# A change to a kernel

A Trainium2 kernel in Tile. Each change is traced through the code before it is run; then its result is given, and at the end why.

## The inputs

From the reference program:

~~~python
D_MODEL = 1024
BATCH = 1
SEQ = 256
DEPTH = 2
GRID_W = 64
CTX_LEN = 256
MLSTM_HEADS = 4
MLSTM_HEAD_DIM = D_MODEL // MLSTM_HEADS
D_MLSTM = MLSTM_HEADS * MLSTM_HEAD_DIM
MLSTM_CHUNK = 64
QK_CONV = 5
N_GATES = 2 * 2 * MLSTM_HEADS
FOURIER_GROUPS = 4
D_FOURIER = D_MODEL
FOURIER_GROUP_DIM = D_FOURIER // FOURIER_GROUPS
D_CONV = D_MODEL
DW_KERNEL = 31
D_FF = 2816
N_BRANCH = 3
D_BRANCH = D_MODEL
ALPHA = (2 * DEPTH) ** 0.25
BETA = (8 * DEPTH) ** -0.25
LN_EPS = 1e-5
IN_SIZES = (D_MLSTM, D_MLSTM, D_MLSTM, N_GATES, D_MLSTM, D_FOURIER, D_CONV, D_CONV, N_BRANCH * D_MODEL)
N_IN = sum(IN_SIZES)
N_QKVG = 3 * D_MLSTM + N_GATES
kernel_name = "hybrid_mlstm_fnet_conformer_prefix_dit"
_drawn_inputs = setup_inputs
def setup_inputs(seed: int = 0) -> dict:
    key = jax.random.key(seed)
    ks = jax.random.split(key, 24)
    nrm = lambda k, s: jax.random.normal(k, s, dtype=jnp.float32)
    i_bias = 0.1 * nrm(ks[10], (DEPTH, 2, 1, MLSTM_HEADS))
    f_bias = jnp.linspace(3.0, 6.0, MLSTM_HEADS, dtype=jnp.float32) + 0.1 * nrm(ks[11], (DEPTH, 2, 1, MLSTM_HEADS))
    return {
        "x": nrm(ks[0], (BATCH, SEQ, D_MODEL)),
        "c": nrm(ks[1], (BATCH, D_MODEL)),
        "ctx": nrm(ks[2], (BATCH, CTX_LEN, D_MODEL)),
        "c_ctx": nrm(ks[3], (D_MODEL,)),
        "w_ada": nrm(ks[4], (DEPTH, D_MODEL, 9 * D_MODEL)) * (0.5 * D_MODEL ** -0.5),
        "b_ada": 0.02 * nrm(ks[5], (DEPTH, 9 * D_MODEL)),
        "ln_g": 1.0 + 0.02 * nrm(ks[6], (DEPTH, 3, D_MODEL)),
        "ln_b": 0.02 * nrm(ks[7], (DEPTH, 3, D_MODEL)),
        "ffn_w1": nrm(ks[8], (DEPTH, 2, D_MODEL, D_FF)) * D_MODEL ** -0.5,
        "ffn_w3": nrm(ks[9], (DEPTH, 2, D_MODEL, D_FF)) * D_MODEL ** -0.5,
        "ffn_w2": nrm(ks[12], (DEPTH, 2, D_FF, D_MODEL)) * (D_FF ** -0.5 * BETA),
        "w_in": nrm(ks[13], (DEPTH, D_MODEL, N_IN)) * D_MODEL ** -0.5,
        "b_gates": jnp.concatenate([i_bias, f_bias], axis=2).reshape(DEPTH, N_GATES),
        "qk_conv_w": nrm(ks[14], (DEPTH, QK_CONV, 2 * D_MLSTM)) * QK_CONV ** -0.5,
        "mh_norm_g": 1.0 + 0.02 * nrm(ks[15], (DEPTH, D_MLSTM)),
        "dw_w": nrm(ks[16], (DEPTH, DW_KERNEL, D_CONV)) * DW_KERNEL ** -0.5,
        "dw_b": 0.02 * nrm(ks[17], (DEPTH, D_CONV)),
        "conv_norm_g": 1.0 + 0.02 * nrm(ks[18], (DEPTH, D_CONV)),
        "conv_norm_b": 0.02 * nrm(ks[19], (DEPTH, D_CONV)),
        "w_branch": nrm(ks[20], (DEPTH, N_BRANCH, D_BRANCH, D_MODEL)) * D_BRANCH ** -0.5,
        "w_out": nrm(ks[21], (DEPTH, D_MODEL, D_MODEL)) * (D_MODEL ** -0.5 * BETA),
    }
def setup_inputs(seed=0):
    import zlib
    import numpy as np
    out = dict(_drawn_inputs(seed))
    spreads = {}
    factors = {'ctx': 2.706,
     'c_ctx': 3.442,
     'b_ada': 5.534,
     'mh_norm_g': 49.999,
     'dw_b': 8.0,
     'conv_norm_g': 38.649,
     'conv_norm_b': 36.773}
    for name, (base, spread) in spreads.items():
        noise = np.random.default_rng([zlib.crc32(name.encode()), seed]).standard_normal(out[name].shape)
        drawn = base * np.exp(spread * noise) if base else spread * noise
        out[name] = jnp.asarray(drawn.astype(out[name].dtype))
    for name, factor in factors.items():
        out[name] = (out[name] * factor).astype(out[name].dtype)
    return out
~~~

## The kernel

This version passes the check below. Parts that the changes do not touch are left out, as marked.

~~~python
import math
from contextlib import ExitStack
import numpy as np
import concourse.bass as bass
from concourse import mybir
F32 = mybir.dt.float32
F32R = mybir.dt.float32r
AF = mybir.ActivationFunctionType
ALU = mybir.AluOpType
PSUM = bass.MemoryType.PSUM
L = 2
P = 128
D = 1024
KT = 8
TX = 256
NH = 4
DH = 256
FF = 2816
FT = 22
GROUPS = [range(0, 6), range(6, 14), range(14, 22)]
QKC = 5
DWC = 31
ALPHA = (2 * L) ** 0.25
EPS = 1e-5
GRID_W = 64
C_ADA = 0
C_LNG = 72
C_LNB = 96
C_QK = 120
C_MH = 200
C_DW = 208
C_DWB = 456
C_CNG = 464
C_CNB = 472
C_BG = 480
NPC = 481
T_Q, T_K, T_O, T_F, T_CV, T_CG, T_MG = 0, 8, 16, 24, 32, 40, 48
NST = 72
XR = slice(0, TX)
CR = slice(TX, 2 * TX)
def hybrid_kernel(tc, x, ctx, pos, cc, wada, pcol, w1, w3, w2a, w2b, wst, wv, wg, wbr, wout, dfc, dft, idn, lnrow, out):
    nc = tc.nc
    es = ExitStack()
    cst = es.enter_context(tc.tile_pool(name="cst", bufs=1))
    wp = es.enter_context(tc.tile_pool(name="wp", bufs=4))
    sp = es.enter_context(tc.tile_pool(name="sp", bufs=1))
    sm = es.enter_context(tc.tile_pool(name="sm", bufs=1))
    mmp = es.enter_context(tc.tile_pool(name="mmp", bufs=4, space=PSUM))
    atp = es.enter_context(tc.tile_pool(name="atp", bufs=4, space=PSUM))
    drp = es.enter_context(tc.tile_pool(name="drp", bufs=1, space=bass.MemoryType.DRAM))
    cnt = [0]
    def nm(s):
        cnt[0] += 1
        return f"{s}_{cnt[0]}"
    def slot(name, w=512, dt=F32):
        return sp.tile([P, 516], dt, tag="S", bufs=NS, name=nm(name))[:, :w]
    def pair(name, T):
        if T <= 256:
            t = slot(name, 512, F32R)
            return t[:, 0:T], t[:, 256:256 + T]
        return slot(name + "H", T, F32R), slot(name + "L", T, F32R)
    def aslot(name, w=512, dt=F32):
        return sp.tile([P, 516], dt, tag="A", bufs=NA, name=nm(name))[:, :w]
    def apair(name, T):
        if T <= 256:
            t = aslot(name, 512, F32R)
            return t[:, 0:T], t[:, 256:256 + T]
        return aslot(name + "H", T, F32R), aslot(name + "L", T, F32R)
    def own(name, bufs, w=512, full=512):
        return sp.tile([P, full], F32, tag=name, bufs=bufs, name=nm(name))[:, :w]
    def small(name, w, bufs=1):
        return sm.tile([P, w], F32, tag=name, bufs=bufs, name=nm(name))
    def bank(pool, name):
        return pool.tile([P, 512], F32, tag="ps", name=nm(name))
    act = nc.scalar.activation
    V = nc.vector
    PE = nc.tensor
    ident = cst.tile([P, P], F32, name="ident")
    nc.sync.dma_start(out=ident, in_=idn)
    sc = cst.tile([P, KT, 32], F32, name="sc")
    cct = cst.tile([P, KT, 2], F32, name="cct")
    nc.sync.dma_start(out=cct, in_=cc)
    pc = cst.tile([P, L, NPC], F32, name="pc")
    pw = aslot("pw", 272).rearrange("p (k c) -> p k c", k=4)
    onem = cst.tile([P, P], F32, name="onem")
    nc.gpsimd.memset(onem, 1.0 / D)
    ones = cst.tile([P, TX], F32, name="ones")
    nc.gpsimd.memset(ones, 1.0)
    mhalf = cst.tile([P, 8], F32, name="mhalf")
    nc.gpsimd.memset(mhalf, -0.5)
    nc.gpsimd.memset(sc, 0.0)
    act(sc[:, :, 0:2], cct, AF.Silu)
    pick = cst.tile([P, 2, 32], F32, name="pick")
    nc.gpsimd.memset(pick, 0.0)
    for s in range(2):
        nc.gpsimd.memset(pick[:, s, s:s + 1], 1.0)
    RT = cst.tile([P, 512], F32, name="RT")
    RM = cst.tile([P, 512], F32, name="RM")
    RMh = cst.tile([P, 512], F32R, name="RMh")
    RMl = cst.tile([P, 512], F32R, name="RMl")
    identr = cst.tile([P, P], F32R, name="identr")
    V.tensor_copy(identr, ident)
    me = cst.tile([P, 2], F32, name="me")
    nc.gpsimd.memset(RT, 0.0)
    nc.gpsimd.memset(RM, 0.0)
    nc.gpsimd.memset(me, 0.0)
    ada = [cst.tile([P, 9, 2, KT], F32, name=f"ada{l}") for l in range(L)]
    mod = [cst.tile([P, 3, 2, 2, KT], F32, name=f"mod{l}") for l in range(L)]
    lng = cst.tile([P, L, 2, 24], F32, name="lng")
    qkw = cst.tile([P, L, 80], F32, name="qkw")
    dww = cst.tile([P, L, 256], F32, name="dww")
    mhg = cst.tile([P, L, KT], F32, name="mhg")
    def col(l, c):
        return pc[:, l, c:c + 1]
    def prep_params():
        for l in range(L):
            V.tensor_scalar(lng[:, l, 0, :], pc[:, l, C_LNG:C_LNG + 24], ALPHA, None, op0=ALU.mult)
            V.tensor_scalar(lng[:, l, 1, :], pc[:, l, C_LNB:C_LNB + 24], ALPHA, None, op0=ALU.mult)
            V.tensor_copy(qkw[:, l, 0:40], pc[:, l, C_QK:C_QK + 40])
            V.tensor_scalar(qkw[:, l, 40:80], pc[:, l, C_QK + 40:C_QK + 80], DH ** -0.5, None, op0=ALU.mult)
            V.tensor_scalar(dww[:, l, 0:248], pc[:, l, C_DW:C_DW + 248], 0.5, None, op0=ALU.mult)
            V.tensor_scalar(mhg[:, l, :], pc[:, l, C_MH:C_MH + 8], 0.5, None, op0=ALU.mult)
    queue = []
    busy = [False]
    def bg(n):
        if busy[0]:
            return
        busy[0] = True
        while n > 0 and queue:
            try:
                next(queue[0])
                n -= 1
            except StopIteration:
                queue.pop(0)
        busy[0] = False
    def flush():
        while queue:
            bg(1)
    rate = [0.0]
    debt = [0.0]
    def tick():
        debt[0] += rate[0]
        n = int(debt[0])
        debt[0] -= n
        bg(n)
    def wchunk(src, w=1024):
        tick()
        with tc.high_priority(offset=PRE):
            raw = wp.tile([P, 1024], F32, tag="raw", bufs=NR, name=nm("raw"))[:, :w]
            nc.sync.dma_start(out=raw, in_=src)
            hi = wp.tile([P, 1024], F32R, tag="hi", bufs=NW, name=nm("whi"))[:, :w]
            lo = wp.tile([P, 1024], F32R, tag="lo", bufs=NW, name=nm("wlo"))[:, :w]
            act(hi, raw, AF.Copy)
            V.tensor_tensor(lo, raw, hi.bitcast(F32), op=ALU.subtract)
        return hi, lo
    def split_into(h, l, src):
        act(h, src, AF.Copy)
        V.tensor_tensor(l, src, h.bitcast(F32), op=ALU.subtract)
    def mm3(ps, W, X, ks, cs, first=True, last=True):
        n = len(ks)
        for i, kt in enumerate(ks):
            wh = W[0][:, i * P:(i + 1) * P]
            wl = W[1][:, i * P:(i + 1) * P]
            xh, xl = X[kt][0][:, cs], X[kt][1][:, cs]
            PE.matmul(ps, wh, xh, start=first and i == 0, stop=False)
            PE.matmul(ps, wh, xl, start=False, stop=False)
            PE.matmul(ps, wl, xh, start=False, stop=last and i == n - 1)
    def proj(tiles, X, nk, T, halves):
        parts = [XR, CR] if halves and T == 512 else [slice(0, T)]
        for r in parts:
            for ps, W, *x_only in tiles:
                if r == XR or not any(x_only):
                    mm3(ps[:, r], W, X, range(nk), r)
    def streams(T):
        return [(0, XR)] if T == TX else [(0, XR), (1, CR)]
    def ada_job(l, v):
        ss = range(1 if l == L - 1 and v > 4 else 2)
        for half in range(2):
            accs = [own("acc", 2) for _ in ss]
            for kt in range(0, KT, 2):
                raw = wp.tile([P, 1024], F32, tag="raw", bufs=NR, name=nm("araw"))
                nc.sync.dma_start(out=raw.rearrange("p (k c) -> p k c", k=2),
                                  in_=wada[l, kt * P:(kt + 2) * P, v * D + 512 * half:v * D + 512 * half + 512]
                                  .rearrange("(k p) c -> p k c", k=2))
                for k in range(2):
                    w = raw[:, 512 * k:512 * k + 512]
                    for s in ss:
                        c = sc[:, kt + k, s:s + 1]
                        if kt + k == 0:
                            V.tensor_scalar(accs[s], w, c, None, op0=ALU.mult)
                        else:
                            V.scalar_tensor_tensor(accs[s], w, c, accs[s], op0=ALU.mult, op1=ALU.add)
                yield
            ps = bank(atp, "adaps")
            for s in ss:
                for j in range(4):
                    PE.matmul(ps[32 * j:32 * j + 32, 0:P], pick[:, s, :], accs[s][:, j * P:(j + 1) * P],
                              start=s == 0, stop=s == ss[-1])
            rows = own("adar", 1, P, P)
            act(rows, ps[:, 0:P], AF.Copy)
            pt = bank(atp, "adat")
            PE.transpose(pt[:, 0:P], rows, ident)
            view = pt[:, 0:P].rearrange("p (j q) -> p j q", j=4)
# ... lines 204 to 208 left out
        if kind == 2 and sub != 1:
            V.tensor_scalar(ada[l][:, v, 0:len(ss), :], ada[l][:, v, 0:len(ss), :], 0.5, None, op0=ALU.mult)
        if kind == 1:
            for s in ss:
                sh, scl = ada[l][:, v - 1, s, :], ada[l][:, v, s, :]
                A, B = mod[l][:, sub, 0, s, :], mod[l][:, sub, 1, s, :]
                pl, ps_ = (l, sub - 1) if sub else (l - 1, 2)
                g = pc[:, pl, C_LNG + 8 * ps_:C_LNG + 8 * ps_ + 8]
                b = pc[:, pl, C_LNB + 8 * ps_:C_LNB + 8 * ps_ + 8]
# ... lines 218 to 223 left out
    def need(l, *vs):
        while any((l, v) not in ready_ada for v in vs):
            bg(1)
    def modcol(l, sub, which, s, dt):
        need(l, 3 * sub, 3 * sub + 1)
        return mod[l][:, sub, which, s, dt:dt + 1]
    def gatecol(l, sub, s, dt):
        need(l, 3 * sub + 2)
        return ada[l][:, 3 * sub + 2, s, dt:dt + 1]
    class Norm:
        def __init__(self):
            self.acc = {}
            self.rest = {0: [], 1: []}
        def add(self, s, y, late=False):
            if late:
                q = own("sq", 2, 256, 256)
# ... lines 240 to 251 left out
            V.tensor_tensor(a[:, 256:512], a[:, 256:512], q, op=ALU.add)
        def token_stats(self, s, pool=atp, center=None):
            ps = bank(pool, "lnps")
            for j in range(4):
# ... lines 256 to 270 left out
        def stats(self, s):
            rr = self.token_stats(s)
            pb = bank(atp, "lnb")
            for j in range(4):
                PE.matmul(pb[:, j * P:(j + 1) * P], rr[:, j:j + 1].to_broadcast([P, P]), ident, start=True, stop=True)
            bc = own("lnbc", 2)
            act(bc, pb, AF.Copy)
            return bc
    def norm_tile(bc, y):
        V.tensor_tensor(y, y, bc[:, 0:256], op=ALU.mult)
        V.tensor_tensor(y, y, bc[:, 256:512], op=ALU.add)
    def new_operand(T):
        return [pair("op", T) for _ in range(KT)]
    def modulate(src, U, dt, l, sub, s, r):
        u = own("u", 3, 256, 256)
        act(u, src, AF.Identity, scale=modcol(l, sub, 0, s, dt), bias=modcol(l, sub, 1, s, dt))
        split_into(U[dt][0][:, r], U[dt][1][:, r], u)
    def ln_close(bc, s, r, ys, nxt, U):
        for dt in range(KT):
            y = ys[dt][:, r]
            norm_tile(bc, y)
            modulate(y, U, dt, nxt[0], nxt[1], s, r)
    later = []
    def rescale(ys, l, j):
        for dt in range(KT):
            y = ys[dt]
            act(y, y, AF.Identity, scale=lng[:, l, 0, 8 * j + dt:8 * j + dt + 1],
                bias=lng[:, l, 1, 8 * j + dt:8 * j + dt + 1])
    def run_later():
        while later:
            later.pop(0)()
    class Output:
        def __init__(self):
            self.rows = []
            for n in range(4):
                t = aslot("lnrow")
                nc.sync.dma_start(out=t, in_=lnrow[:, n, :])
                self.rows.append(t)
            self.ps = [[bank(atp, "outps") for _ in range(2)] for _ in range(2)]
        def add(self, dt, y, g):
            c = dt % 4 * P
            yg = own("u", 3, 256, 256)
            act(yg, y, AF.Copy, scale=g)
            for tt in range(2):
                PE.transpose(self.ps[dt // 4][tt][:, c:c + P], yg[:, tt * P:(tt + 1) * P], ident)
        def finish(self, N):
            cent = {}
            def center(st):
                nm_ = small("nmean", 2)
                V.tensor_scalar(nm_, st[:, 0:2], -1.0, None, op0=ALU.mult)
                for hf in range(2):
                    for tt in range(2):
                        cent[hf, tt] = o = aslot("outs")
                        V.scalar_tensor_tensor(o, self.rows[hf], nm_[:, tt:tt + 1], self.ps[hf][tt],
                                               op0=ALU.mult, op1=ALU.add)
            rr = N.token_stats(0, mmp, center)
            for hf in range(2):
                for tt in range(2):
                    o = cent[hf, tt]
                    V.scalar_tensor_tensor(o, o, rr[:, tt:tt + 1], self.rows[2 + hf], op0=ALU.mult, op1=ALU.add)
                    nc.sync.dma_start(out=out[tt * P:(tt + 1) * P, hf * 512:hf * 512 + 512], in_=o)
    def residual(ps, ys, dt, l, sub, s, r, psr):
        V.scalar_tensor_tensor(ys[dt][:, r], ps[:, psr], gatecol(l, sub, s, dt), ys[dt][:, r],
                               op0=ALU.mult, op1=ALU.add)
    def closing(ys, l, sub, T, get_chunk, X, ks, nxt):
        N = Norm()
        O = Output() if nxt is None else None
        tail = TAIL if T == 512 else 0
        U = None
        for dt in range(KT - tail):
            ps = bank(mmp, "clo")
            mm3(ps[:, 0:T], get_chunk(dt), X, ks, slice(0, T))
            for s, r in streams(T):
                residual(ps, ys, dt, l, sub, s, r, r)
                N.add(s, ys[dt][:, r], T == TX and dt == KT - 1)
            if O and dt:
                O.add(dt - 1, ys[dt - 1], col(l, C_LNG + 8 * sub + dt - 1))
        bcs = {}
        if tail:
            W = {dt: get_chunk(dt) for dt in range(KT - tail, KT)}
            for s, r in streams(T):
                for dt in range(KT - tail, KT):
                    ps = bank(mmp, "clo")
                    mm3(ps[:, 0:256], W[dt], X, ks, r)
                    residual(ps, ys, dt, l, sub, s, r, slice(0, 256))
                    N.add(s, ys[dt][:, r], s == 0 and dt == KT - 1)
                bcs[s] = N.stats(s)
        if O:
            O.add(KT - 1, ys[KT - 1], col(l, C_LNG + 8 * sub + KT - 1))
            O.finish(N)
            return None
        U = new_operand(T)
        for s, r in streams(T):
            ln_close(bcs[s] if s in bcs else N.stats(s), s, r, ys, nxt, U)
        later.append(lambda y=ys: rescale(y, l, sub))
        return U
    def ffn(l, i, X, ys, T, nxt):
        sub = 2 * i
        G = {}
        def gated(fts, halves=False):
            tiles = []
            for ft in fts:
                for n, w in enumerate((w1, w3)):
                    W = ready[ft][n] if ft in ready else wchunk(w[l, i, ft])
                    tiles.append((bank(mmp, "ffps"), W))
                ready.pop(ft, None)
            proj(tiles, X, KT, T, halves)
            for n, ft in enumerate(fts):
                p1, p3 = tiles[2 * n][0], tiles[2 * n + 1][0]
                sg = aslot("sg", T)
                act(sg, p1[:, 0:T], AF.Silu)
                V.tensor_tensor(sg, p3[:, 0:T], sg, op=ALU.mult)
                G[ft] = pair("g", T) if T == TX else (aslot("gh", T, F32R), slot("gl", T, F32R))
                split_into(G[ft][0], G[ft][1], sg)
        gated([0, 1], not ready)
        run_later()
        for ft in range(2, 7):
            gated([ft])
        for gi, grp in enumerate(GROUPS):
            def chunk(dt):
                if gi == 0:
                    return wchunk(w2a[l, i, dt], 768)
                return wchunk(w2b[l, i, gi - 1, dt])
            if gi == 2:
                flush()
                U = closing(ys, l, sub, T, chunk, G, list(grp), nxt)
                break
            for dt in range(KT):
                ps = bank(mmp, "w2ps")
                mm3(ps[:, 0:T], chunk(dt), G, list(grp), slice(0, T))
                for s, r in streams(T):
                    residual(ps, ys, dt, l, sub, s, r, r)
            for ft in grp:
                del G[ft]
            for ft in range(grp[-1] + 2, min(grp[-1] + 10, FT)):
                gated([ft])
        return U
    def conv_taps(dst, src, wcols, n, T):
        dv = dst.rearrange("p (s t) -> p s t", t=TX)
        sv = src.rearrange("p (s t) -> p s t", t=TX)
        for j in range(n):
            o = j - n // 2
            if o == 0:
                continue
            a, b = max(0, -o), TX - max(0, o)
            V.scalar_tensor_tensor(dv[:, :, a:b], sv[:, :, a + o:b + o], wcols[:, j:j + 1], dv[:, :, a:b],
                                   op0=ALU.mult, op1=ALU.add)
            yield
    def mixer(l, X, ys, nxt):
        TQ = 512 if l == 0 else TX
        last = l == L - 1
        hs = drp.tile([KT, P, TQ], F32, name=f"hs{l}")
        cs = drp.tile([KT, P, TQ], F32, name=f"cs{l}")
        pg = bank(mmp, "gps")
        first = [(pg, wchunk(wg[l]))]
        early = {}
        for t in (T_K, T_K + 1, T_Q):
            early[t] = bank(atp, "qk")
            first.append((early[t], wchunk(wst[l, t]), t == T_Q and last))
        proj(first, X, KT, 512, True)
        (restore,) = later
        del later[:]
        for dt in range(KT):
            nc.sync.dma_start(out=hs[dt], in_=ys[dt][:, 0:TQ])
        gs = aslot("gs")
        act(gs, pg, AF.Identity, bias=col(l, C_BG))
        lf = aslot("lf")
        mn = aslot("mn")
        act(lf, gs, AF.Abs)
        act(lf, lf, AF.Exp, scale=-1.0)
        act(lf, lf, AF.Ln, bias=ones[:, 0:1])
        V.tensor_scalar(mn, gs, 0.0, None, op0=ALU.min)
        V.tensor_tensor(lf, mn, lf, op=ALU.subtract)
        RF = aslot("RF")
        for s, r in ((1, CR), (0, XR)):
            for d in range(2):
                q = 64 * d
                def rev(ap):
                    return ap[:, ::-1] if d else ap
# ... lines 450 to 460 left out
        for tt in range(4):
# ... lines 462 to 468 left out
        E = small("E", 8)
        idv = ident.rearrange("p (d q) -> p d q", d=2)[:, :, 0:4]
        V.tensor_scalar(E.rearrange("p (d h) -> p d h", d=2), idv, me[:, 1:2], None, op0=ALU.mult)
        pe = bank(atp, "pe")
        PE.matmul(pe[:, 0:8], ones[:, 0:P], E, start=True, stop=True)
        fend = small("fend", 8)
# ... lines 475 to 478 left out
        NC = Norm()
        def conv_job(dt):
# ... lines 481 to 495 left out
            for s, r in streams(TQ):
                NC.add(s, y[:, r])
            nc.sync.dma_start(out=cs[dt], in_=y)
            yield
        for dt in range(KT):
            queue.append(conv_job(dt))
        rate[0] = (RC1 if last else RC0) / 100
        Ha = [slot("ha", TQ) for _ in range(KT)]
        Vt = {}
        def qk_tile(t, tile, T):
            if t + tile in early:
                ps = early.pop(t + tile)
            else:
                ps = bank(mmp, "qk")
                proj([(ps, wchunk(wst[l, t + tile]))], X, KT, T, False)
            o = slot("qk", T)
            w = qkw[:, l, 5 * (t + tile):5 * (t + tile) + 5]
            act(o, ps[:, 0:T], AF.Identity, scale=w[:, 2:3])
            for _ in conv_taps(o, ps[:, 0:T], w, QKC, T):
                pass
            return o
        def v_pair(hp):
            Ws = [wchunk(wv[l, hp, c]) for c in range(4)]
            for t0 in (0, 2):
                pss = [bank(mmp, "v") for _ in range(2)]
                for kt in range(KT):
                    wh, wl = (w[:, (kt % 2) * 512:(kt % 2) * 512 + 512] for w in Ws[kt // 2])
                    for ps, tt in zip(pss, (t0, t0 + 1)):
                        xh, xl = (a[:, tt * P:(tt + 1) * P] for a in X[kt])
                        PE.matmul(ps, xh, wh, start=kt == 0, stop=False)
                        PE.matmul(ps, xh, wl, start=False, stop=False)
                        PE.matmul(ps, xl, wh, start=False, stop=kt == KT - 1)
                for ps, tt in zip(pss, (t0, t0 + 1)):
                    v = slot("v", 516)
                    vv = v.rearrange("p (h e) -> p h e", h=2)
                    act(vv[:, :, 0:256], ps.rearrange("p (h e) -> p h e", h=2), AF.Copy)
                    V.tensor_scalar(vv[:, :, 256:258], vv[:, :, 0:2], 1.0, 1.0, op0=ALU.min, op1=ALU.max)
                    Vt[2 * hp, tt] = v[:, 0:257]
                    Vt[2 * hp + 1, tt] = v[:, 258:515]
        lay = [[(0, 0, 256), (256, 128, 128)], [(0, 0, 128), (128, 0, 256)]]
        def weigh(h, s, qT, kT):
            c0 = TX * s
            def scores(k0):
                ps = bank(atp, "pS")
                for st in range(2):
                    for kt in range(2):
                        PE.matmul(ps[:, st * 256:(st + 1) * 256], kT[kt][:, k0 + st * P:k0 + (st + 1) * P],
                                  qT[kt][:, c0:c0 + 256], start=kt == 0, stop=kt == 1)
                return ps
            pS = scores(c0)
            pC = scores(TX) if s == 0 else None
            Pm, Pc = [], []
            for d in range(2):
                pb = bank(atp, "pb")
                one = identr[:, 64 * d + h:64 * d + h + 1].to_broadcast([P, P])
                PE.matmul(pb[:, 0:256], one, RMh[:, c0:c0 + 256], start=True, stop=False)
                PE.matmul(pb[:, 0:256], one, RMl[:, c0:c0 + 256], start=False, stop=True)
                if s == 0:
                    w = aslot("pc")
                    for st in range(2):
                        act(w[:, st * 256:(st + 1) * 256], pb[:, 0:256], AF.Exp, scale=-1.0,
                            bias=actx[:, st, d, h:h + 1])
                    V.tensor_tensor(w, pC, w, op=ALU.mult)
                    Pc.append(w)
                pm = aslot("pm", 384)
                for st, (c, t, n) in enumerate(lay[d]):
                    act(pm[:, c:c + n], pb[:, t:t + n], AF.Exp, scale=-1.0, bias=acol[:, 2 * s + st, d, h:h + 1])
                    dc = c + (st * P - t)
                    sgn = -1 if d else 1
                    nc.gpsimd.affine_select(pm[:, dc:dc + P], pm[:, dc:dc + P], pattern=[[sgn, P]],
                                            compare_op=ALU.is_ge, fill=0.0, base=0, channel_multiplier=-sgn)
                    V.tensor_tensor(pm[:, c:c + n], pS[:, st * 256 + t:st * 256 + t + n], pm[:, c:c + n], op=ALU.mult)
                Pm.append(pm)
            return Pm, Pc
        def values(h, s, Pm, Pc):
            hh = aslot("hh")
            for tt in range(2):
                ho = hh[:, tt * 256:(tt + 1) * 256]
                rc = small("rc", 2, 4)
                for d in range(2):
                    pn = bank(atp, "pn")
                    terms = []
                    for st, (c, t, n) in enumerate(lay[d]):
                        if t <= tt * P < t + n:
                            cc_ = c + tt * P - t
                            terms.append((Pm[d][:, cc_:cc_ + P], Vt[h, 2 * s + st]))
                    if s == 0:
                        for st in range(2):
                            terms.append((Pc[d][:, st * 256 + tt * P:st * 256 + (tt + 1) * P], Vt[h, 2 + st]))
                    for n, (a, b) in enumerate(terms):
                        PE.matmul(pn[:, 0:257], a, b, start=n == 0, stop=n == len(terms) - 1)
                    act(rc[:, d:d + 1], pn[:, 256:257], AF.Abs)
                    V.tensor_scalar(rc[:, d:d + 1], rc[:, d:d + 1], enm[:, 2 * s + tt, d, h:h + 1], None, op0=ALU.max)
                    V.reciprocal(rc[:, d:d + 1], rc[:, d:d + 1])
                    if d == 0:
# ... lines 591 to 599 left out
                nc.gpsimd.tensor_tensor(rs[:, 1:2], rs[:, 0:1], mhalf[:, 0:1], op=ALU.pow)
                V.tensor_scalar(ho, ho, mv[:, 0:1], rs[:, 1:2], op0=ALU.subtract, op1=ALU.mult)
            return hh
        def gated_heads(h, s, hh, so):
            c0 = TX * s
            pT = bank(atp, "pT")
            for vt in range(2):
                for tt in range(2):
                    PE.transpose(pT[:, vt * 256 + tt * P:vt * 256 + tt * P + P],
                                 hh[:, tt * 256 + vt * P:tt * 256 + vt * P + P], ident)
            for vt in range(2):
                V.tensor_tensor(Ha[2 * h + vt][:, c0:c0 + 256], pT[:, vt * 256:(vt + 1) * 256],
                                so[vt][:, c0:c0 + 256], op=ALU.mult)
        gates = {}
        def gate_ahead(b, dt):
            pm_ = bank(mmp, "mg")
            proj([(pm_, wchunk(wst[l, T_MG + 8 * b + dt]))], X, KT, TQ, False)
            gates[b, dt] = th = aslot("th", TQ)
            act(th, pm_[:, 0:TQ], AF.Tanh, scale=0.5)
        done = []
        kTs = {}
        def keys(h):
            if h < NH and h not in kTs:
                kTs[h] = [qk_tile(T_K, 2 * h + i, 512) for i in range(2)]
        for h in range(NH):
# ... lines 625 to 635 left out
            for i in range(2):
                dt = 2 * h + i
                ps = bank(mmp, "o")
                proj([(ps, wchunk(wst[l, T_O + dt]))], X, KT, TQ, False)
                o = slot("so", TQ)
                act(o, ps[:, 0:TQ], AF.Tanh, scale=0.5)
                act(o, o, AF.Identity, scale=mhg[:, l, dt:dt + 1], bias=mhg[:, l, dt:dt + 1])
                so.append(o)
            for n in order:
                done.append((h, n, values(h, n, *pw_.pop(n)), so))
        for dt in range(LA0):
            gate_ahead(0, dt)
        while done:
            gated_heads(*done.pop(0))
        merged = [None] * KT
        def branch(b, H, at=None, do=None):
            for dt in range(KT):
                if dt == at:
                    do()
                if (b, dt) not in gates:
                    gate_ahead(b, dt)
                th = gates.pop((b, dt))
                pb_ = bank(mmp, "br")
                proj([(pb_, wchunk(wbr[l, b, dt]))], H, KT, TQ, False)
                if b == 0:
                    merged[dt] = slot("mrg", TQ)
                    V.scalar_tensor_tensor(merged[dt], th, 1.0, pb_[:, 0:TQ], op0=ALU.add, op1=ALU.mult)
                else:
                    V.scalar_tensor_tensor(th, th, 1.0, pb_[:, 0:TQ], op0=ALU.add, op1=ALU.mult)
                    V.tensor_tensor(merged[dt], merged[dt], th, op=ALU.add)
        def operand_of(src):
            U = []
            for dt in range(KT):
                U.append(pair("op", TQ))
                split_into(U[dt][0], U[dt][1], src[dt])
            return U
        def table(src, w):
            raw = aslot("tabr", w)
            nc.sync.dma_start(out=raw, in_=src)
            t = (aslot("tabh", w, F32R), aslot("tabl", w, F32R))
            split_into(t[0], t[1], raw)
            return t
        chan = table(dfc, 512)
        time = [table(dft[:, k, :], 516) for k in range(2)]
        branch(0, operand_of(Ha))
        del Ha
        mid = small("mid", 16)
        midr = [sm.tile([P, 16], F32R, tag=t, bufs=1, name=nm(t)) for t in ("midh", "midl")]
        Hb = [None] * KT
        def groups(g):
            fT = []
            for i in range(2):
                ps = bank(mmp, "f")
                proj([(ps, wchunk(wst[l, T_F + 2 * g + i]))], X, KT, TQ, False)
                f = apair("f", TQ)
                split_into(f[0], f[1], ps[:, 0:TQ])
                fT.append(f)
            return fT
        def over_channels(g, s, fT):
            pq = []
            ps = bank(atp, "pq")
            for tt in range(2):
                o = ps[:, tt * 256:(tt + 1) * 256]
                for ct in range(2):
                    fh, fl = (a[:, s * TX + tt * P:s * TX + (tt + 1) * P] for a in fT[ct])
                    ch, cl = (a[:, ct * 256:(ct + 1) * 256] for a in chan)
                    PE.matmul(o, fh, ch, start=ct == 0, stop=False)
                    PE.matmul(o, fh, cl, start=False, stop=False)
                    PE.matmul(o, fl, ch, start=False, stop=ct == 1)
            for tt in range(2):
                o = ps[:, tt * 256:(tt + 1) * 256]
                t = aslot("pq", 512, F32R)
                hi, lo = t[:, 0:256], t[:, 256:512]
                V.tensor_copy(mid[:, (2 * s + tt) * 4 + g:(2 * s + tt) * 4 + g + 1], o[:, P:P + 1])
                act(hi[:, 0:P], o[:, 0:P], AF.Copy)
                act(hi[:, P:256], o[:, P:256], AF.Copy, scale=-1.0)
                V.tensor_tensor(lo[:, 0:P], o[:, 0:P], hi[:, 0:P].bitcast(F32), op=ALU.subtract)
                V.scalar_tensor_tensor(lo[:, P:256], o[:, P:256], -1.0, hi[:, P:256].bitcast(F32),
                                       op0=ALU.mult, op1=ALU.subtract)
                z = t.bitcast(F32).rearrange("p (a b) -> p a b", a=2)[:, :, P:P + 1]
                nc.gpsimd.memset(z, 0.0)
                pq.append((hi, lo))
            return pq
        def over_time(g, s, r, pq):
            ps = bank(atp, "hb")[:, 0:TX + 2]
            n = 0
            for tt in range(2):
                for part in range(2):
                    ph, pl = (a[:, part * P:(part + 1) * P] for a in pq[tt])
                    ch, cl = (a[:, part * 258:(part + 1) * 258] for a in time[tt])
                    PE.matmul(ps, ph, ch, start=n == 0, stop=False)
                    PE.matmul(ps, ph, cl, start=False, stop=False)
                    PE.matmul(ps, pl, ch, start=False, stop=n == 3)
                    n += 1
            fwd, bwd = ps[:, 0:TX], ps[:, 1:TX + 1][:, ::-1]
            split_into(Hb[g][0][:, r], Hb[g][1][:, r], fwd)
            split_into(Hb[4 + g][0][:, r], Hb[4 + g][1][:, r], bwd)
        fT = [groups(0)]
        for g in range(4):
            Hb[g] = pair("op", TQ)
            Hb[4 + g] = pair("op", TQ)
            pqs = [over_channels(g, s, fT[g]) for s, r in streams(TQ)]
            if g < 3:
                fT.append(groups(g + 1))
            for s, r in streams(TQ):
                over_time(g, s, r, pqs[s])
        n = 8 * len(streams(TQ))
        split_into(midr[0][:, 0:n], midr[1][:, 0:n], mid[:, 0:n])
        ps = bank(atp, "mid")[0:4]
        for s, r in streams(TQ):
            for tt in range(2):
                mh, ml = (m[:, (2 * s + tt) * 4:(2 * s + tt) * 4 + 4] for m in midr)
                ch, cl = (a[:, 0:TX] for a in time[tt])
                PE.matmul(ps[:, r], mh, ch, start=tt == 0, stop=False)
                PE.matmul(ps[:, r], mh, cl, start=False, stop=False)
                PE.matmul(ps[:, r], ml, ch, start=False, stop=tt == 1)
        rows = [a[0:4] for a in apair("mid", TQ)]
        split_into(rows[0], rows[1], ps[:, 0:TQ])
        for g in range(4):
            for part in range(2):
                nc.sync.dma_start(out=Hb[4 + g][part][0:1, :].bitcast(F32),
                                  in_=rows[part][g:g + 1, :].bitcast(F32))
        Hc = []
        def conv_norm():
# ... lines 760 to 762 left out
            for dt in range(KT):
                y = aslot("cn", TQ)
                nc.sync.dma_start(out=y, in_=cs[dt])
                for s, r in streams(TQ):
                    norm_tile(bcs[s], y[:, r])
                act(y, y, AF.Silu, scale=col(l, C_CNG + dt), bias=col(l, C_CNB + dt))
                hc = pair("op", TQ)
                split_into(hc[0], hc[1], y)
                Hc.append(hc)
        branch(1, Hb, CNAT, conv_norm)
        del Hb
        for dt in range(LA2):
            gate_ahead(2, dt)
        branch(2, Hc)
        del Hc
        M = []
        ys = []
        for dt in range(KT):
            m = pair("op", TQ)
            act(m[0], merged[dt], AF.Copy, scale=0.5)
            V.scalar_tensor_tensor(m[1], merged[dt], 0.5, m[0].bitcast(F32), op0=ALU.mult, op1=ALU.subtract)
            M.append(m)
            merged[dt] = None
            y = slot("y", TQ)
            nc.sync.dma_start(out=y, in_=hs[dt])
            ys.append(y)
        restore(ys)
        U = closing(ys, l, 1, TQ, lambda dt: wchunk(wout[l, dt]), M, range(KT), nxt)
        return U, ys
    U = new_operand(512)
    ys = [slot("y") for _ in range(KT)]
    ready = {}
    for part in range(4):
        ps = bank(atp, "adaps")
        dts = range(2 * part, 2 * part + 2)
        k2 = slice(2 * part, 2 * part + 2)
        for kt in range(0, KT, 2):
            raw = wp.tile([P, 1024], F32, tag="raw", bufs=NR, name=nm("araw"))
            for k in range(2):
                nc.sync.dma_start(out=raw[:, 512 * k:512 * k + 512].rearrange("p (v c) -> p v c", v=2),
                                  in_=wada[0, (kt + k) * P:(kt + k + 1) * P, 0:2 * D]
                                  .rearrange("k (v c) -> k v c", v=2)[:, :, 256 * part:256 * part + 256])
            for k in range(2):
                for j in range(4):
                    PE.matmul(ps[32 * j:32 * j + 32, 0:P], sc[:, kt + k, :],
                              raw[:, 512 * k + P * j:512 * k + P * j + P],
                              start=kt + k == 0, stop=kt + k == KT - 1)
            if part == 0 and kt == 0:
                nc.sync.dma_start(out=pw, in_=pos)
                nc.sync.dma_start(out=pc, in_=pcol)
            if kt % 4 == 2:
                dt = 2 * part + kt // 4
                nc.sync.dma_start(out=ys[dt][:, XR], in_=x[:, dt, :])
                nc.sync.dma_start(out=ys[dt][:, CR], in_=ctx[:, dt, :])
                yv = ys[dt][:, XR].rearrange("p (r c) -> p r c", c=GRID_W)
                pv = pw[:, dt, 0:4].unsqueeze(2) if dt < 4 else pw[:, dt - 4, 4:4 + GRID_W].unsqueeze(1)
                V.tensor_tensor(yv, yv, pv.to_broadcast([P, 4, GRID_W]), op=ALU.add)
        rows = own("adar", 1, P, P)
        act(rows, ps[:, 0:P], AF.Copy)
        pt = bank(atp, "adat")
        PE.transpose(pt[:, 0:P], rows, ident)
        view = pt[:, 0:P].rearrange("p (v hf q) -> p v hf q", v=2, hf=2)
        for v in range(2):
            bias = pc[:, 0, C_ADA + 8 * v + 2 * part:C_ADA + 8 * v + 2 * part + 2]
            for s in range(2):
                V.tensor_tensor(ada[0][:, v, s, k2], view[:, v, :, s], bias, op=ALU.add)
        for s in range(2):
            V.tensor_scalar(mod[0][:, 0, 0, s, k2], ada[0][:, 1, s, k2], 1.0, None, op0=ALU.add)
            V.tensor_copy(mod[0][:, 0, 1, s, k2], ada[0][:, 0, s, k2])
        for dt in dts:
            for s, r in streams(512):
                modulate(ys[dt][:, r], U, dt, 0, 0, s, r)
        ready.setdefault(part // 2, []).append(wchunk((w1, w3)[part % 2][0, 0, part // 2]))
    for dt in range(KT):
        act(ys[dt], ys[dt], AF.Copy, scale=ALPHA)
    prep_params()
    jobs = [(0, v) for v in range(2, 9)] + [(1, v) for v in range(9)]
    def background(n, r):
        queue.extend(ada_job(*j) for j in jobs[:n])
        del jobs[:n]
        rate[0] = r / 100
    background(J0, RA0)
    U = ffn(0, 0, U, ys, 512, (0, 1))
    rate[0] = 0.0
    U, ys = mixer(0, U, ys, (0, 2))
    background(J1, RA1)
    U = ffn(0, 1, U, ys, 512, (1, 0))
    background(len(jobs), RA2)
    U = ffn(1, 0, U, ys, 512, (1, 1))
    rate[0] = 0.0
    U, ys = mixer(1, U, ys, (1, 2))
    ffn(1, 1, U, ys, TX, None)
    es.close()
NS = 40
NA = 14
NR = 4
NW = 5
PRE = 140
TAIL = 4
J0 = 7
J1 = 4
RA0 = 135
RA1 = 75
RA2 = 75
RC0 = 240
RC1 = 255
LA0 = 2
LA2 = 2
CNAT = 6
def _tiles(w, cols):
    *lead, K, M = w.shape
    n = len(lead)
    a = w.reshape(*lead, K // P, P, M // cols, cols)
    a = a.transpose(*range(n), n + 2, n + 1, n, n + 3)
    return np.ascontiguousarray(a).reshape(*lead, M // cols, P, K // P * cols)
def _cols(a):
    *lead, K = a.shape
    a = a.reshape(*lead, K // P, P)
    return np.moveaxis(a, -1, 0)
def _sincos(rows, cols, d):
    quarter = d // 4
    f = np.float32
    omega = f(1.0) / (f(10000.0) ** (np.arange(quarter, dtype=f) / f(quarter)))
    r = np.arange(rows, dtype=f)[:, None] * omega
    c = np.arange(cols, dtype=f)[:, None] * omega
    re = np.concatenate([np.sin(r), np.cos(r)], axis=-1)
    ce = np.concatenate([np.sin(c), np.cos(c)], axis=-1)
    return np.concatenate([re.T.reshape(4, P, rows), ce.T.reshape(4, P, cols)], axis=2).transpose(1, 0, 2).astype(f)
def _feature_major(a):
    return np.ascontiguousarray(a.T.reshape(KT, P, -1).transpose(1, 0, 2))
def layout(i):
# ... lines 894 to 896 left out
    a["ctx"] = _feature_major(i["ctx"][0])
    a["pos"] = _sincos(TX // GRID_W, GRID_W, D)
    a["cc"] = np.ascontiguousarray(np.stack([_cols(i["c"][0]), _cols(i["c_ctx"])], axis=-1))
    a["wada"] = np.ascontiguousarray(i["w_ada"])
# ... lines 901 to 943 left out
NAMES = ["x", "ctx", "pos", "cc", "wada", "pcol", "w1", "w3", "w2a", "w2b", "wst", "wv", "wg", "wbr", "wout", "dfc",
         "dft", "idn", "lnrow"]
def kernel(**inputs):
# ... lines 947 to 952 left out
    for k in NAMES:
        v = arrays[f"in_{k}_dram"]
        aps.append(nc.dram_tensor(f"in_{k}_dram", v.shape, mybir.dt.from_np(v.dtype), kind="ExternalInput").ap())
    o = nc.dram_tensor("out_0_dram", (TX, D), F32, kind="ExternalOutput").ap()
# ... lines 957 to 961 left out
~~~

## The check

Each version is built for the chip and then run in the instruction-level simulator with its race detector on. The run must end, and the outputs must be finite and agree with the reference within bounds. A version can fail by a data race, a semaphore race, a deadlock, NaN or inf, wrong values, a read of memory that it has not written, or a refusal by the build. The simulator fills memory that was never written with NaN and refuses most reads of bytes that still belong to an earlier tile. Tile gives a tile its slot at its first write; tiles of one tag take their slots in the order in which the code first writes them, while other ready work may be reordered; a deadlock over slots is found when the kernel is built. The race detector takes semaphore waits and drains, with what follows from them, as order. Queue order serves between TensorE's matmuls and transposes, except in the row-tile case below; on another engine it does not order a compute instruction's write after an earlier compute instruction's read, whatever the distance. It also counts as data races, when nothing orders them, two engines on one PSUM bank and 32-partition quadrant, reads included; two matmuls from different row tiles of one tiling mode into one bank and quadrant; and two Pool instructions in which different Q7 cores both read or both write the same 16 partitions, the cores being counted from each operand's start partition. A wait on an engine's compute instruction covers its earlier compute instructions. Most reads of SBUF or PSUM bytes last written under another tensor's name are refused, padding included.

## Change 1, to the kernel above

~~~diff
--- before.py
+++ after.py
@@ -53,14 +53,16 @@
         cnt[0] += 1
         return f"{s}_{cnt[0]}"
     def slot(name, w=512, dt=F32):
-        return sp.tile([P, 516], dt, tag="S", bufs=NS, name=nm(name))[:, :w]
+        return sp.tile([P, 512], dt, tag="S", bufs=NS, name=nm(name))[:, :w]
+    def vslot(name, w=512, dt=F32):
+        return sp.tile([P, 516], dt, tag="V", bufs=8, name=nm(name))[:, :w]
     def pair(name, T):
         if T <= 256:
             t = slot(name, 512, F32R)
             return t[:, 0:T], t[:, 256:256 + T]
         return slot(name + "H", T, F32R), slot(name + "L", T, F32R)
     def aslot(name, w=512, dt=F32):
-        return sp.tile([P, 516], dt, tag="A", bufs=NA, name=nm(name))[:, :w]
+        return sp.tile([P, 512], dt, tag="A", bufs=NA, name=nm(name))[:, :w]
     def apair(name, T):
         if T <= 256:
             t = aslot(name, 512, F32R)
@@ -75,6 +77,8 @@
     act = nc.scalar.activation
     V = nc.vector
     PE = nc.tensor
+    pad = sp.tile([P, 48], F32, tag="pad", bufs=1, name="pad")
+    nc.gpsimd.memset(pad[0:1, 0:1], 0.0)
     ident = cst.tile([P, P], F32, name="ident")
     nc.sync.dma_start(out=ident, in_=idn)
     sc = cst.tile([P, KT, 32], F32, name="sc")
@@ -154,8 +158,11 @@
             V.tensor_tensor(lo, raw, hi.bitcast(F32), op=ALU.subtract)
         return hi, lo
     def split_into(h, l, src):
-        act(h, src, AF.Copy)
-        V.tensor_tensor(l, src, h.bitcast(F32), op=ALU.subtract)
+        first = act(h, src, AF.Copy)
+        return first, V.tensor_tensor(l, src, h.bitcast(F32), op=ALU.subtract)
+    def after(late, early):
+        tc.add_manual_dep(late.ins, early.ins.name,
+                          mybir.DependencyInfo(mybir.DependencyClass.Sync, mybir.DependencyReason.DATA), reason="slots")
     def mm3(ps, W, X, ks, cs, first=True, last=True):
         n = len(ks)
         for i, kt in enumerate(ks):
@@ -526,7 +533,7 @@
                         PE.matmul(ps, xh, wl, start=False, stop=False)
                         PE.matmul(ps, xl, wh, start=False, stop=kt == KT - 1)
                 for ps, tt in zip(pss, (t0, t0 + 1)):
-                    v = slot("v", 516)
+                    v = vslot("v", 516)
                     vv = v.rearrange("p (h e) -> p h e", h=2)
                     act(vv[:, :, 0:256], ps.rearrange("p (h e) -> p h e", h=2), AF.Copy)
                     V.tensor_scalar(vv[:, :, 256:258], vv[:, :, 0:2], 1.0, 1.0, op0=ALU.min, op1=ALU.max)
@@ -658,25 +665,27 @@
                 pb_ = bank(mmp, "br")
                 proj([(pb_, wchunk(wbr[l, b, dt]))], H, KT, TQ, False)
                 if b == 0:
-                    merged[dt] = slot("mrg", TQ)
+                    merged[dt] = vslot("mrg", TQ)
                     V.scalar_tensor_tensor(merged[dt], th, 1.0, pb_[:, 0:TQ], op0=ALU.add, op1=ALU.mult)
                 else:
                     V.scalar_tensor_tensor(th, th, 1.0, pb_[:, 0:TQ], op0=ALU.add, op1=ALU.mult)
                     V.tensor_tensor(merged[dt], merged[dt], th, op=ALU.add)
+        ends = []
         def operand_of(src):
             U = []
             for dt in range(KT):
                 U.append(pair("op", TQ))
-                split_into(U[dt][0], U[dt][1], src[dt])
+                ends.append(split_into(U[dt][0], U[dt][1], src[dt])[1])
             return U
-        def table(src, w):
+        def table(src, w, how):
             raw = aslot("tabr", w)
-            nc.sync.dma_start(out=raw, in_=src)
+            nc.sync.dma_start(out=raw.rearrange(how, c=256), in_=src)
             t = (aslot("tabh", w, F32R), aslot("tabl", w, F32R))
             split_into(t[0], t[1], raw)
             return t
-        chan = table(dfc, 512)
-        time = [table(dft[:, k, :], 516) for k in range(2)]
+        chan = table(dfc, 512, "p (a c) -> p (a c)")
+        time = [table(dft[:, k, :].rearrange("p (a c) -> p a c", c=258)[:, :, 0:256], 512, "p (a c) -> p a c")
+                for k in range(2)]
         branch(0, operand_of(Ha))
         del Ha
         mid = small("mid", 16)
@@ -717,19 +726,22 @@
                 pq.append((hi, lo))
             return pq
         def over_time(g, s, r, pq):
-            ps = bank(atp, "hb")[:, 0:TX + 2]
+            ps = bank(atp, "hb")[:, 0:TX]
             n = 0
             for tt in range(2):
                 for part in range(2):
                     ph, pl = (a[:, part * P:(part + 1) * P] for a in pq[tt])
-                    ch, cl = (a[:, part * 258:(part + 1) * 258] for a in time[tt])
+                    ch, cl = (a[:, part * TX:(part + 1) * TX] for a in time[tt])
                     PE.matmul(ps, ph, ch, start=n == 0, stop=False)
                     PE.matmul(ps, ph, cl, start=False, stop=False)
                     PE.matmul(ps, pl, ch, start=False, stop=n == 3)
                     n += 1
-            fwd, bwd = ps[:, 0:TX], ps[:, 1:TX + 1][:, ::-1]
-            split_into(Hb[g][0][:, r], Hb[g][1][:, r], fwd)
-            split_into(Hb[4 + g][0][:, r], Hb[4 + g][1][:, r], bwd)
+            after(split_into(Hb[g][0][:, r], Hb[g][1][:, r], ps)[0], ends[-1])
+            a, b = r.start, r.start + 1
+            back = ps[:, 1:TX][:, ::-1]
+            split_into(Hb[4 + g][0][:, b:r.stop], Hb[4 + g][1][:, b:r.stop], back)
+            act(Hb[4 + g][0][:, a:b], ps[:, 0:1], AF.Copy)
+            V.tensor_tensor(Hb[4 + g][1][:, a:b], ps[:, 0:1], Hb[4 + g][0][:, a:b].bitcast(F32), op=ALU.subtract)
         fT = [groups(0)]
         for g in range(4):
             Hb[g] = pair("op", TQ)
@@ -782,15 +794,14 @@
             act(m[0], merged[dt], AF.Copy, scale=0.5)
             V.scalar_tensor_tensor(m[1], merged[dt], 0.5, m[0].bitcast(F32), op0=ALU.mult, op1=ALU.subtract)
             M.append(m)
-            merged[dt] = None
-            y = slot("y", TQ)
+            y, merged[dt] = merged[dt], None
             nc.sync.dma_start(out=y, in_=hs[dt])
             ys.append(y)
         restore(ys)
         U = closing(ys, l, 1, TQ, lambda dt: wchunk(wout[l, dt]), M, range(KT), nxt)
         return U, ys
     U = new_operand(512)
-    ys = [slot("y") for _ in range(KT)]
+    ys = [vslot("y") for _ in range(KT)]
     ready = {}
     for part in range(4):
         ps = bank(atp, "adaps")
@@ -853,7 +864,7 @@
     U, ys = mixer(1, U, ys, (1, 2))
     ffn(1, 1, U, ys, TX, None)
     es.close()
-NS = 40
+NS = 34
 NA = 14
 NR = 4
 NW = 5
~~~

### Trace

1. The hunks in order.
 - `slot` and `aslot` tiles shrink from 516 to 512 columns; a new tag "V" has 8 buffers of 516.
 - `pad` is a new [128, 48] tile, written in one element and never read.
 - `split_into` returns its ACT and DVE instructions; `after` adds a manual dependency.
 - `v_pair` tiles and `merged` move to tag V.
 - `operand_of` collects its DVE instructions in `ends`.
 - `table` takes a view, and `time` loads 2 x 256 columns instead of 516.
 - `over_time` uses 256 columns; the mirrored half becomes a 255-column copy and a 1-column copy.
 - The reload target `y` becomes the old `merged[dt]` tile, and the first `ys` move to V.
 - `NS` goes from 40 to 34.

2. Does any printed user of S or A still need more than 512 columns? The wide requests were `slot("v", 516)`, now `vslot`, and `table(..., 516)`, now 512. `pw` asks 272, `pm` 384, `tabh` and `tabl` take `w` = 512, and `pn` is a PSUM bank. The vv view with h=2 still covers 516 columns of a V tile. Lines 450 to 468 are left out and are not judged. Closed for the printed ones.

3. Does the time table keep its values? The source `dft[:, k, :]` becomes [128, 2, 258], cut to [128, 2, 256]. The destination `raw.rearrange("p (a c) -> p a c", c=256)` is [128, 2, 256]. Cosine therefore lies at 0:256 and sine at 256:512. `over_time` reads `part * TX`, giving 0:256 and 256:512. The mid product reads 0:256, the cosine part, as before. For `chan` the view is the identity on 512 columns. All 512 columns of raw are written before `split_into` reads them.

4. Is the mirrored half equal? Before, backward column j took ps[256-j]: j=0 took column 256, j=1 column 255, j=255 column 1. Now `ps[:, 1:TX][:, ::-1]` holds 255 values, columns 255 down to 1, going to columns b..stop-1, so j=1 gets 255, j=128 gets 128 and j=255 gets 1. Column j=0 gets ps[0]. A DFT of length 256 has equal frequencies 0 and 256, in cosine and sine. `layout` is partly left out, but the mirror only makes sense with that table. For CR, a=256 and b=257, and 257:512 has 255 columns. For TQ = 256 only XR runs, 1:256. The whole row is covered.

5. Are those operands legal? ACT and DVE read fp32 PSUM at 4-byte multiples and write SBUF at 4-byte multiples. Each DVE instruction has one PSUM input and one SBUF input, within the PSUM page of the Trainium skill (at most one PSUM tensor input). The matmul moving width is 256, one bank. ACT and DVE read the same bank, which Tile orders as a same-bank pair. The later DMA into row 0 of `Hb[4+g]` overlaps both pieces, and the tracked accesses of one tile order it.

6. Does tag V with 8 buffers suffice? Initial `ys` take 8. In `mixer` they are last read by the hs stores (and the earlier modulate). `v_pair` makes 2 tiles for each t0 in (0, 2), 4 per pair, and keys `2*hp`, `2*hp+1` cover four heads with two pairs: 8 tiles. They need only the `ys` releases, all from earlier instructions. `merged` takes 8 in branch 0, after `while done` has emitted every head's last step; each V tile's last reader is in `values`, ahead of that. Then no new V tile is made: `y` is the merged tile itself. Mixer 1 repeats it with 256-wide merged tiles. No ninth live tile is found.

7. Is the in-place reuse ordered? `act(m[0], merged[dt])` and the DVE `m[1]` read it, then `nc.sync.dma_start(out=y, in_=hs[dt])` writes it. Same tile, so Tile tracks write after read on both engines. hs was stored before from the old `ys` and is tracked too. `restore(ys)` passes the new list to `lambda y=ys`, and the old default is not used. For layer 0 width 512, for layer 1 width 256, both filled by the load.

8. Is S with 34 enough? FFN: X holds 16, and gl tiles live at most 6..14, 9, making 25. Closing: 8 gl plus 16 new operands, 24, X being finished. Heads: X 16, Ha growing to 8, keys and queries 2+2, next keys 2, gates 2 with perhaps 2 pending. With Ha at 6 near the last head, where `h < NH` makes no next keys, that is about 28 to 30. The order lines 625 to 635 are left out.

9. The tight spot: `operand_of(Ha)` in layer 0. At step dt live tiles are 16 + (8-dt) + 2(dt+1): 26 at dt=0, 30 at dt=4, 33 at dt=7. That fits 34. Afterwards 32, with merged no longer in S, so the former total of 40 becomes 32. `conv_job` is partly left out; a tile of it in S would take from the one spare, but its own work could run on and release it. No printed line forces a cycle.

10. Hb and Hc. Hb pairs total 16 after branch 0's H is finished: 32. `conv_norm` is called at dt=6 of branch 1 and asks for 16 Hc tiles while Hb is live. Two fit and the rest wait for branch 1's last reads. Those reads need th tiles from A: 8 "cn" tiles ahead plus th for dt 6 and 7 make 10 of 14, the tables having been read for the last time earlier. No S tile is needed by branch 1, since merged exists already. M takes 16 after X and Hc end; closing adds 16, 32 in all.

11. Can `after` close a cycle? The from-instruction is the ACT of `over_time`, the named one the last DVE of `operand_of`. The latter is traced earlier and needs only Ha and slots that step 9 shows obtainable. `operand_of` runs once per mixer before `over_time`, so `ends[-1]` exists. The edge points backward in program order.

12. Space: 54 tiles of 2064, padded to 2080, are 112320 bytes. Now 48 x 2048 + 8 x 2080 + 192 = 115136, a growth of 2816. Printed parts: wp 57344, cst about 21088, printed `own` tags 13824; with 115136 that is about 207392 against about 212,800. The Norm accumulators, small tiles and any conv buffers are partly left out, so the total cannot be formed. Two 2048-byte accumulators and about 1 KiB of small tiles would still fit. This stays an open risk.

13. `pad` has one written element and no reader, so no unwritten byte is read. The memset is a Pool write to SBUF, legal.

14. Forecast: no fault follows from the printed lines. The riskiest new access is the hs load over `merged[dt]`, closed by Tile's tracking of the two reads in step 7; next come the 33 of 34 slots and the unseen part of the space sum. A pass is expected.

Verdict before the run: it passes the check (chance of passing: 80 in 100).

### Result

The version passed the check. It also gave the right result on a Trainium2 chip.

## Why change 1 passed

A near version deadlocked:

~~~text
DeadlockException: Deadlock detected!
Tile opL_1037_6276 (needed by I-6278, InstTensorTensor from kernel.py::161) is waiting for a slot of tag 'S' of pool 'sp' (bufs=32); all of that tag's slots are held by ha_632_3928, opH_1022_6247, opH_1024_6251, opH_1026_6255, opH_1028_6259, opH_1030_6263, opH_1032_6267, opH_1034_6271, opH_1036_6275, opH_566_3529, opH_568_3531, opH_570_3533, opH_572_3535, opH_574_3537, opH_576_3539, opH_578_3541, opH_580_3543, opL_1023_6248, opL_1025_6252, opL_1027_6256, opL_1029_6260, opL_1031_6264, opL_1033_6268, opL_1035_6272, opL_567_3530, opL_569_3532, opL_571_3534, opL_573_3536, opL_575_3538, opL_577_354 [cut]
[cut]
~~~

From that version to this one (the hunks that bear on the fault; 8 others are left out):

~~~diff
--- before.py
+++ after.py
@@ -662,24 +666,25 @@
                 proj([(pb_, wchunk(wbr[l, b, dt]))], H, KT, TQ, False)
                 if b == 0:
-                    merged[dt] = slot("mrg", TQ)
+                    merged[dt] = vslot("mrg", TQ)
                     V.scalar_tensor_tensor(merged[dt], th, 1.0, pb_[:, 0:TQ], op0=ALU.add, op1=ALU.mult)
                 else:
                     V.scalar_tensor_tensor(th, th, 1.0, pb_[:, 0:TQ], op0=ALU.add, op1=ALU.mult)
                     V.tensor_tensor(merged[dt], merged[dt], th, op=ALU.add)
+        ends = []
         def operand_of(src):
             U = []
             for dt in range(KT):
                 U.append(pair("op", TQ))
-                split_into(U[dt][0], U[dt][1], src[dt])
+                ends.append(split_into(U[dt][0], U[dt][1], src[dt])[1])
             return U
-        def table(src, w):
-            new = vslot if w > 512 else aslot
-            raw = new("tabr", w)
-            nc.sync.dma_start(out=raw, in_=src)
-            t = (new("tabh", w, F32R), new("tabl", w, F32R))
+        def table(src, w, how):
+            raw = aslot("tabr", w)
+            nc.sync.dma_start(out=raw.rearrange(how, c=256), in_=src)
+            t = (aslot("tabh", w, F32R), aslot("tabl", w, F32R))
             split_into(t[0], t[1], raw)
             return t
-        chan = table(dfc, 512)
-        time = [table(dft[:, k, :], 516) for k in range(2)]
+        chan = table(dfc, 512, "p (a c) -> p (a c)")
+        time = [table(dft[:, k, :].rearrange("p (a c) -> p a c", c=258)[:, :, 0:256], 512, "p (a c) -> p a c")
+                for k in range(2)]
         branch(0, operand_of(Ha))
         del Ha
@@ -858,5 +865,5 @@
     ffn(1, 1, U, ys, TX, None)
     es.close()
-NS = 32
+NS = 34
 NA = 14
 NR = 4
~~~

The tightest place is `operand_of(Ha)` in the first mixer. At step dt, tag S holds the 16 tiles of X, 8-dt tiles of Ha and 2(dt+1) new ones, which is 33 at dt=7. `NS = 34` covers that with one spare.

The near version had 32 buffers. Its message shows the shortfall exactly:
- The holders are `ha_632_3928`, 16 X tiles (`opH_566` to `opH_580` with their L halves), 8 new H tiles (`opH_1022` to `opH_1036`) and 7 new L tiles, 32 in all.
- The last L tile, `opL_1037_6276`, needs a 33rd.

`ha_632_3928` cannot be released before the subtraction I-6278 has read it, and that subtraction writes the tile lacking a slot. X stays live because later gates and projections read it.

The rule is that Tile gives a slot at first write and finds the deadlock at build. It comes from the stated check and the message.

After this point `merged` matters. Near, `slot("mrg", TQ)` would add 8 to X and H, 40 against 32. Here `vslot` keeps S at 32. That second shortage is not run. The kernel before the change had 40 buffers, which held both peaks.

The trace in hindsight. Step 9 decided the case: its 26, 30 and 33 recount correctly, and the near message confirms that 32 slots are one too few. Steps 6 and 10 recount too: 8 V tiles, and X plus Hb at 32 with two S slots over.

Step 8's head total and step 9's remark on `conv_job` rested on left-out lines. Step 4's equal columns 0 and 256 rested on the unprinted table. Step 12's 207392 bytes recounts, but its sum was incomplete. The pass settles those doubts about slots, values and space for this version. Whether the edge made by `after` is needed is not run.

To carry over. When a change lowers a tag's `bufs` or moves tiles between tags, count the live tiles at each step of a loop that allocates new operands before it releases its sources, including tiles kept for later readers.
